# A change to a kernel

A Trainium2 kernel in raw Bass. Each change is traced through the code before it is run; then its result is given, and at the end why.

## The inputs

From the reference program:

~~~python
D_MODEL = 1024
BATCH = 1
SEQ = 512
DEPTH = 1
HEAD_DIM = 64
DIFF_HEADS = 8
DIFF_VDIM = 2 * HEAD_DIM
NSA_HEADS = 16
NSA_GROUPS = 4
NSA_HPG = NSA_HEADS // NSA_GROUPS
CMP_BLOCK = 32
CMP_STRIDE = 16
CMP_HIDDEN = 256
SEL_BLOCK = 64
SEL_TOP = 16
WINDOW = 512
FORCED_SCORE = 1e4
D_FF = 4 * D_MODEL
ROPE_THETA = 10000.0
EPS = 1e-6
Q_BLOCK = 128
DIFF_QK = DIFF_HEADS * 2 * HEAD_DIM
DIFF_V = DIFF_HEADS * DIFF_VDIM
NSA_Q = NSA_HEADS * HEAD_DIM
NSA_KV = NSA_GROUPS * HEAD_DIM
NSA_GATE = NSA_HEADS * 3
MERGE_GATE = 2 * D_MODEL
COLUMN_SPLITS = (DIFF_QK, DIFF_QK, DIFF_V, NSA_Q, NSA_KV, NSA_KV, NSA_KV, NSA_KV, NSA_KV, NSA_KV, NSA_GATE, MERGE_GATE)
D_IN = DIFF_QK * 2 + DIFF_V + NSA_Q + 6 * NSA_KV + NSA_GATE + MERGE_GATE
DEPTH_2 = 2
N_HEADS_A = D_MODEL // HEAD_DIM
WIDTH_A = N_HEADS_A * HEAD_DIM
N_Q_HEADS_B = D_MODEL // HEAD_DIM
N_KV_HEADS_B = 4
GROUP_B = N_Q_HEADS_B // N_KV_HEADS_B
WIDTH_B = N_Q_HEADS_B * HEAD_DIM
WINDOW_2 = 128
def setup_inputs(seed=0):
    out = dict(first_inputs(seed))
    for name, value in second_inputs(seed + 1).items():
        if name != "x":
            out[name + "_2"] = value
    return out
def setup_inputs(seed=0):
    import zlib
    import numpy as np
    out = dict(_drawn_inputs(seed))
    spreads = {}
    factors = {'ln_mix_g': 3.172,
     'diff_q_norm_g': 5.131,
     'diff_k_norm_g': 6.444,
     'diff_lambda_q1': 8.0,
     'diff_lambda_k2': 3.293,
     'diff_subln_g': 5.649,
     'nsa_q_norm_g': 8.0,
     'nsa_k_norm_g': 8.0,
     'cmp_pos_k': 8.0,
     'cmp_pos_v': 3.539,
     'ln_mlp_g': 3.121,
     'norm_a_g_2': 8.0,
     'b_forget_2': 8.0,
     'qnorm_a_g_2': 8.0,
     'knorm_a_g_2': 8.0,
     'kv_norm_g_2': 8.0,
     'knorm_b_g_2': 8.0,
     'norm_b_g_2': 8.0,
     'qnorm_b_g_2': 8.0,
     'sinks_2': 55.136}
    for name, (base, spread) in spreads.items():
        noise = np.random.default_rng([zlib.crc32(name.encode()), seed]).standard_normal(out[name].shape)
        drawn = base * np.exp(spread * noise) if base else spread * noise
        out[name] = __import__('jax').numpy.asarray(drawn.astype(out[name].dtype))
    for name, factor in factors.items():
        out[name] = (out[name] * factor).astype(out[name].dtype)
    return out
~~~

## The kernel

This version passes the check below. Parts that the changes do not touch are left out, as marked.

~~~python
from contextlib import ExitStack
import concourse.bass as bass
import numpy as np
from concourse import mybir
F32 = mybir.dt.float32
F32R = mybir.dt.float32r
BF16 = mybir.dt.bfloat16
I32 = mybir.dt.int32
ALU = mybir.AluOpType
ACT = mybir.ActivationFunctionType
AX = mybir.AxisListType
P = 128
S = 512
NT = S // P
D = 1024
KT = D // P
HD = 64
EPS = 1e-6
MASKED = -1e30
LAMBDA_INIT = 0.2
FF = 4096
CMP_BLOCK, CMP_STRIDE = 32, 16
# ... lines 23 to 26 left out
HI, LO = 0, 1
# ... lines 28 to 39 left out
UK = 4
def plan():
# ... lines 42 to 58 left out
    half = FF // 2
# ... lines 60 to 76 left out
    out, unit, group, normed, turned, relus, tables, freed = {}, 0, 0, 0, 0, 0, [], {"act": 0, "dve": 0}
    for name, groups in runs.items():
        out[name] = []
        for n, w, c, r, units, kind, src, then in groups:
# ... lines 81 to 98 left out
class Unit:
    def __init__(self, n, slot, half):
        self.n, self.slot, self.half = n, slot, half
    def after(self):
        return Unit(self.n + 1, 1 - self.slot, self.half + self.slot)
    def before(self):
        return Unit(self.n - 1, 1 - self.slot, self.half - 1 + self.slot)
    def first(self):
        return isinstance(self.n, int) and self.n < 2
class Attention:
    def __init__(self, name, units, stage=0, banded=False, lead=0, run=None):
        self.sink = int(name == "swa")
        self.name, self.units, self.stage, self.banded = name, units, stage, banded
        self.is_diff, self.is_nsa, self.is_fox, self.is_swa = (name == x for x in ("diff", "nsa", "fox", "swa"))
        self.lead, self.run, self.steps = lead, run, NT * units
# ... lines 114 to 118 left out
        return sum(self.width(x) + self.sink for x in range(t))
    def queries(self, j):
        return [t for t in range(NT) if self.first_key(t) <= j <= t]
# ... lines 122 to 134 stand in the diff
        return m + self.lead if 0 <= m and m + self.lead < SIDE_TILES else None
    def split_at(self, m):
        j = m - 2 + self.lead
        return j // 2 + 2 if j >= 0 and j % 2 == 0 and j // 2 < 4 else None
DIFF = Attention("diff", 8, 2)
NSA = Attention("nsa", 16, 3)
# ... lines 141 to 148 stand in the diff
    with ExitStack() as ctx:
        KB = 1024
        at = {"ht": 0, "raw": 32, "spl": 48, "qkv": 80, "mx": 128, "y": 144, "sc": 160}
        arena = ctx.enter_context(nc.sbuf_tensor("arena", [P, 188 * KB // 4], F32))
        base = nc.sbuf_base - 188 * KB
        def region(name, where, shape, dt=F32, plus=0):
            return nc.alloc_sbuf_tensor_at(name, [P, *shape], dt, offset=base + at[where] * KB + plus)
        def sb(name, shape, dt=F32):
            return ctx.enter_context(nc.sbuf_tensor(name, [P, *shape], dt))
        def sem(name):
            return ctx.enter_context(nc.semaphore(name))
# ... lines 160 to 163 left out
        QKV = region("qkv", "qkv", [NT, 3072])
# ... lines 165 to 171 left out
        SQ = region("sq", "sc", [NT, W])
        R2 = region("r2", "sc", [4, W], plus=8 * KB)
        STQ = region("stq", "sc", [2, NT, P])
        STV = region("stv", "sc", [2, NT, P], plus=4 * KB)
        QKT = region("qkt", "sc", [2, 2, 2, S], F32R, plus=8 * KB)
# ... lines 177 to 183 stand in the diff
        CREM = region("crem", "sc", [2, S], plus=12 * KB)
        TS = region("ts", "sc", [2, S], plus=8 * KB)
        RR8 = region("rr8", "sc", [P], plus=12 * KB)
        W1 = region("w1", "y", [16, CMP_HIDDEN])
        XK = region("xk", "sc", [16, GROUPS, N_CMP], plus=8 * KB)
        HID = region("hid", "sc", [2, GROUPS * N_CMP], plus=21 * KB)
        QC = region("qc", "sc", [KT, S])
# ... lines 191 to 197 stand in the diff
        GAIN = sb("gain", [len(SETS) + 1, HD])
        LNG, SUBG, LAM = sb("lng", [5, KT]), sb("subg", [1]), sb("lam", [4])
        LAMV = region("lamv", "sc", [4, HD], plus=27 * KB)
        SS, RT, XS = sb("ss", [NT * 8]), sb("rt", [NT * 8]), sb("xs", [4, NT])
        NM, LS, RR, RG = [sb(x, [2, 2, NT]) for x in ("nm", "ls", "rr", "rg")]
# ... lines 203 to 224 left out
        ONEB = sb("oneb", [2], BF16)
        XD = nc.dram_tensor("x_parked", [P, NT * D], F32).ap()
        CUMD = nc.dram_tensor("decay_sums", [1, 16 * 3 * S], BF16).ap()
        PS = ctx.enter_context(nc.psum_tensor("ps", [P, 8, 512], F32))
        SRC = {"ht": HT, "ys": YS, "uu": UU}
        ACC = {"mx": MX, "gg": GG}
        raw_full = [sem("raw_full0"), sem("raw_full1")]
        hi_done, lo_done, unit_used = sem("hi_done"), sem("lo_done"), sem("unit_used")
        freed = {"act": sem("freed_act"), "dve": sem("freed_dve")}
        loads, ln_in, consts, x_in = sem("loads"), sem("ln_in"), sem("consts"), [sem("x_in0"), sem("x_in1")]
        n_sq, n_red, n_ms, n_rt, n_rs, n_qs, n_rot, n_qc, n_done, tab = [sem(x) for x in (
            "n_sq", "n_red", "n_ms", "n_rt", "n_rs", "n_qs", "n_rot", "n_qc", "n_done", "tab")]
        x_part, x_res, x_sq, x_ms, x_rt, x_rs, x_n, x_tr, x_hi, x_lo = [sem(x) for x in (
            "x_part", "x_res", "x_sq", "x_ms", "x_rt", "x_rs", "x_n", "x_tr", "x_hi", "x_lo")]
        lam_d, small_act = sem("lam_d"), sem("small_act")
        nw_full, nw_zero, nw_hi, nw_lo, nw_used, nw_cm = [sem(x) for x in (
            "nw_full", "nw_zero", "nw_hi", "nw_lo", "nw_used", "nw_cm")]
        y_sq, y_mean, y_rt, y_ri, y_t, y_hi, y_lo = [sem(x) for x in (
            "y_sq", "y_mean", "y_rt", "y_ri", "y_t", "y_hi", "y_lo")]
        g_add, g_hi, g_lo = [sem(x) for x in ("g_add", "g_hi", "g_lo")]
        u_relu, u_sq, u_hi, u_lo = [sem(x) for x in ("u_relu", "u_sq", "u_hi", "u_lo")]
        f_link, f_tr, cum_out, fox_ck0, fox_ck1 = [sem(x) for x in (
            "f_link", "f_tr", "cum_out", "fox_ck0", "fox_ck1")]
        p_link, sink_in, out_done = [sem(x) for x in ("p_link", "sink_in", "out_done")]
        fox_ck = [fox_ck0, fox_ck1]
        A = {a.name: {k: sem(f"{a.name}_{k}") for k in (
# ... lines 251 to 253 left out
        BESIDE = {k: sem(f"beside_{k}") for k in (
            "tq", "tk", "th", "qt", "kt", "s", "mx", "e", "r", "scaled", "pt_tr", "pt_a", "pt_b", "v", "o",
            "tile", "kept", "silu", "gated")}
        A["fox"] = A["swa"] = BESIDE
        BEFORE = dict(tq=8, tk=8, th=16, qt=8, kt=8, s=64, mx=64, e=32, r=32, scaled=32, pt_tr=32, pt_a=32, pt_b=32,
# ... lines 259 to 264 stand in the diff
        q_tr, q_kept, q_s, q_link, q_e, q_n, q_pt, q_pc, q_o, q_y = [sem(x) for x in (
            "q_tr", "q_kept", "q_s", "q_link", "q_e", "q_n", "q_pt", "q_pc", "q_o", "q_y")]
        SOFTMAX = [(x, g) for g in range(2) for x in ("max", "less")]
# ... lines 268 to 286 left out
        NEXT_GROUP = [RUNS[r][0]["group"] for r in ("diff_in", "mlp", "fox_in", "swa_in")]
        SIDE = {a.name: RUNS[a.run][0] for a in (FOX, SWA)}
        TURNS = {a.name: a.turns() for a in (FOX, SWA)}
        def score_bank(a, s, h):
            return 4 * (1 - SIDE[a.name]["group"] % 2) + 2 * (s % 2) + h
# ... lines 292 to 299 stand in the diff
            return QKV[:, :, P * m:P * m + P]
        def by_tile(x):
            return x.rearrange("p (t n) -> p t n", n=P)
# ... lines 303 to 316 left out
        def _(sp):
# ... lines 318 to 333 left out
            def side_weights(a, j):
# ... lines 335 to 337 left out
                c = g["col"] + SIDE_W * j
                sp.dma_start(wide(RAW[:, n % 2]), I[g["weight"]][0][:, c:c + SIDE_W]
                             .rearrange("(k p) n -> p k n", p=P)).then_inc(raw_full[n % 2], 16)
# ... lines 341 to 348 stand in the diff
                    if not (isinstance(m.n, int) and m.n == 0):
                        sp.wait_ge(s["tk"], m.n)
                    for dst, src in pieces(m)[0]:
                        sp.dma_start(dst, src).then_inc(s["stage"], 16)
                def v(m):
# ... lines 354 to 356 left out
                    sp.dma_start(dst, src).then_inc(s[f"vstage{m.slot}"], 16)
# ... lines 358 to 371 left out
            sp.wait_ge(n_done, 4)
# ... lines 373 to 389 left out
            sp.wait_ge(n_done, 8)
# ... lines 391 to 409 left out
            sp.dma_start(XD, X[:].rearrange("p t n -> p (t n)")).then_inc(x_parked, 16)
            weights(RUNS["fox_in"], skip=4)
            sp.wait_ge(f_link, N_FORGET + 5)
            sp.dma_start(CUMD.rearrange("a (h s) -> (a h) s", s=3 * S), C3[0:16].rearrange("h c s -> h (c s)"))\
# ... lines 414 to 420 stand in the diff
            side_weights(FOX, 2)
            side_weights(FOX, 3)
# ... lines 423 to 442 left out
        def _(act):
# ... lines 444 to 447 left out
            def side_hi(n, part):
                if n not in SIDE_UNITS:
                    act.activation(SPL[:, n % 2, HI, 2 * part:2 * part + 2], RAW[:, n % 2, 2 * part:2 * part + 2],
                                   ACT.Copy).then_inc(hi_done, 1)
# ... lines 452 to 460 left out
            def split_hi(n, hold=()):
# ... lines 462 to 478 left out
                for k in range(2):
                    act.activation(SPL[:, n % 2, HI, 2 * k:2 * k + 2], RAW[:, n % 2, 2 * k:2 * k + 2],
                                   ACT.Copy).then_inc(hi_done, 1)
            def evict(g):
                then, b0 = g["then"], 4 * (g["group"] % 2)
                if then[0] == "relu2":
# ... lines 485 to 491 left out
                    for b in range(4):
                        act.wait_ge(u_sq, 4 * g["relus"] + b + 1)
                        act.activation(UU[:, HI, k0 + b], R2[:, b], ACT.Copy).then_inc(u_hi, 1)
# ... lines 495 to 529 left out
            def run(groups, hold=(), primed=False, follow=False, first=None, at={}, norm=0):
                units = [(g, u) for g in groups for u in range(g["units"])]
                start = units[0][0]["unit"]
                end = start + len(units) + (2 if follow else 0)
# ... lines 534 to 575 left out
            def attend(a):
# ... lines 577 to 588 left out
                def turned(m, j):
# ... lines 590 to 594 left out
                    act.activation(PT[odd][:, 0 if a.is_diff else idx % 2, 0:w], PS[:, 4 + odd, 0:w], ACT.Copy)\
                       .then_inc(s["pt_b" if odd else "pt_a"], 1)
                def high_qk(m, i):
# ... lines 598 to 600 left out
                    act.activation(QKT[:, m.slot, i, HI], PS[:, 7], ACT.Copy).then_inc(s["th"], 1)
# ... lines 602 to 625 left out
            def attend_beside(a):
# ... lines 627 to 643 left out
                def high(m, i):
                    if i:
                        act.wait_ge(*need(a, "tk", a.keys_of(m) + 1))
                    else:
# ... lines 648 to 656 stand in the diff
                    else:
                        act.wait_ge(*need(a, "tile", k // 2 + 1))
                    act.activation(MX[:, k], PS[:, turn_bank(a, SIDE_BANK)], ACT.Copy).then_inc(s["kept"], 1)
# ... lines 660 to 663 left out
                def split(m, part):
                    if a.split_at(m) is None:
                        return
                    n = g["unit"] + a.split_at(m)
                    act.wait_ge(raw_full[n % 2], 16 * (n // 2 + 1))
                    act.wait_ge(unit_used, n - 1)
                    side_hi(n, part)
                def silu(k):
                    act.activation(MX[:, k], MX[:, k], ACT.Silu).then_inc(s["silu"], 1)
# ... lines 673 to 702 stand in the diff
                s, base = A[a.name], 2 * KT if a.is_fox else 3 * KT
                g = SIDE[a.name]
                act.wait_ge(unit_used, g["unit"] + g["units"])
                for k in range(KT):
                    act.wait_ge(*need(a, "gated", k + 1))
                    act.activation(HT[:, HI, k], MX[:, k], ACT.Copy).then_inc(y_hi, 1)
# ... lines 709 to 714 left out
            def split_y():
                act.wait_ge(A["nsa"]["o"], NSA.units // 2)
                for k in range(KT):
                    act.activation(YS[:, HI, k], Y[:, k], ACT.Copy).then_inc(y_hi, 1)
            def sub_norm():
# ... lines 720 to 729 left out
                for k in range(KT):
                    act.wait_ge(y_t, k + 1)
                    act.activation(YS[:, HI, k], Y[:, k], ACT.Copy).then_inc(y_hi, 1)
# ... lines 733 to 741 left out
            def compressed():
                hidden(1)
                act.wait_ge(c_tr, 3)
                act.wait_ge(consts, 11)
# ... lines 746 to 754 left out
            def compressed_branch():
                act.wait_ge(c_vb, 1)
                for k in range(KT):
                    act.wait_ge(q_tr, k + 1)
                    act.activation(QC[:, k], PS[:, k], ACT.Copy).then_inc(q_kept, 1)
# ... lines 760 to 762 left out
                for g in range(GROUPS):
                    act.wait_ge(q_pt, g + 1)
                    act.activation(PC[:, g], PS[:, 4 + g], ACT.Copy).then_inc(q_pc, 1)
                for k in range(KT):
                    act.wait_ge(q_o, k + 1)
                    act.activation(Y[:, k], PS[:, k % 4], ACT.Copy).then_inc(q_y, 1)
# ... lines 769 to 775 left out
            act.wait_ge(consts, 10)
# ... lines 777 to 797 left out
        def _(dve):
# ... lines 799 to 853 left out
            def norm_one(g):
                if g["then"][0] != "norm":
                    return
                _, col, heads, name = g["then"]
# ... lines 858 to 877 left out
            def norm_two(g):
                if g["then"][0] != "norm":
                    return
                _, col, heads, name = g["then"]
# ... lines 882 to 937 left out
            def run(groups, primed=False, follow=False, first=None, at={}, norm=0):
                units = [(g, u) for g in groups for u in range(g["units"])]
                start = units[0][0]["unit"]
                end = start + len(units) + (2 if follow else 0)
# ... lines 942 to 994 left out
            def attend(a):
                s = A[a.name]
                def maxima(m, t):
                    idx = NT - 1 - t
                    w = a.width(t)
                    for h in range(2):
                        n = 8 * m.n + 2 * idx + h + 1
                        bank, top = PS[:, 2 * (idx % 2) + h], NM[:, m.slot, h, t:t + 1]
# ... lines 1003 to 1017 left out
                def turned(m, j):
# ... lines 1019 to 1024 left out
                    dve.tensor_copy(PT[1][:, idx % 2, 0:w], PS[:, 5, 0:w]).then_inc(s["pt_b"], 1)
                def low_qk(m, i):
                    dve.wait_ge(s["th"], 2 * m.n + i + 1)
                    dve.tensor_tensor(QKT[:, m.slot, i, LO], PS[:, 7], QKT[:, m.slot, i, HI].bitcast(F32), ALU.subtract)\
                       .then_inc(s["kt" if i else "qt"], 1)
# ... lines 1030 to 1074 left out
            def attend_beside(a):
                s, g, place = A[a.name], SIDE[a.name], TURNS[a.name]
                def maxima(n):
# ... lines 1078 to 1080 left out
                    for h in range(2):
                        bank = PS[:, score_bank(a, n, h)]
# ... lines 1083 to 1094 left out
                def turned(n):
                    w = a.width(NT - 1 - n % NT)
                    dve.wait_ge(*need(a, "pt_tr", n + 1))
                    reach(dve, *need(a, "v", n - 1))
                    dve.tensor_copy(PTS[1][:, n % 2, 0:w], PS[:, turn_bank(a, PT_BANK + 1), 0:w]).then_inc(s["pt_b"], 1)
# ... lines 1100 to 1111 stand in the diff
                for n in range(a.steps + 1):
# ... lines 1113 to 1128 stand in the diff
                    dve.wait_ge(y_hi, base + k + 1)
                    dve.tensor_tensor(HT[:, LO, k], MX[:, k], HT[:, HI, k].bitcast(F32), ALU.subtract).then_inc(y_lo, 1)
                for k in range(KT):
# ... lines 1132 to 1138 left out
            def narrow_lo(i, n):
                for half in range(2):
                    dve.wait_ge(nw_hi, 2 * i + half + 1)
                    dve.tensor_tensor(narrow_split(LO, half, n), NW[:, 4 * half:4 * half + 4, 0:n],
                                      narrow_split(HI, half, n).bitcast(F32), ALU.subtract).then_inc(nw_lo, 1)
            def low_y(c, src, k):
                dve.wait_ge(y_hi, KT * c + k + 1)
                dve.tensor_tensor(YS[:, LO, k], src[:, k], YS[:, HI, k].bitcast(F32), ALU.subtract).then_inc(y_lo, 1)
# ... lines 1147 to 1175 left out
            def decay_sums():
# ... lines 1177 to 1179 left out
                for i in range(3):
                    dve.wait_ge(f_link, N_FORGET + 2 * i)
                    dve.tensor_copy(C3[r, i], left).then_inc(f_link, 1)
                    if i < 2:
                        dve.wait_ge(f_link, N_FORGET + 2 * i + 1)
                        dve.tensor_tensor(CREM[r, i], left, C3[r, i], ALU.subtract).then_inc(f_link, 1)
# ... lines 1186 to 1243 left out
            def compressed_branch():
                dve.wait_ge(c_tr, 4)
                dve.tensor_tensor(VB[:], PS[:, 7].rearrange("p (g n) -> p g n", n=P),
                                  BLK[:].unsqueeze(1).to_broadcast([P, GROUPS, P]), ALU.mult).then_inc(c_vb, 1)
# ... lines 1248 to 1250 left out
                for step, g in SOFTMAX:
# ... lines 1252 to 1254 left out
                    by_tile = rcp.rearrange("p (t h) -> p t h", t=NT)
# ... lines 1256 to 1304 left out
            run(RUNS["swa_out"], primed=True, first=lambda: gated(SWA))
        @block.gpsimd
        def _(pool):
# ... lines 1308 to 1326 stand in the diff
            for b in range(2):
                small.append((GAIN[:, 3 + b], I["nsa_k_norm_g"][0, 1 + b:2 + b, :].partition_broadcast(P)))
            small.append((GAIN[:, 9], I["nsa_k_norm_g"][0, 0:1, :].partition_broadcast(P)))
            for i, nm in ((5, "qnorm_a_g_2"), (6, "knorm_a_g_2"), (8, "qnorm_b_g_2")):
                small.append((GAIN[:, i], I[nm][0:1, :].partition_broadcast(P)))
# ... lines 1332 to 1351 left out
            def norm_parts(g):
# ... lines 1353 to 1358 left out
                _, col, heads, name = g["then"]
# ... lines 1360 to 1362 left out
                if n:
                    pool.wait_ge(n_done, n)
# ... lines 1365 to 1380 left out
            def attend(a):
                s = A[a.name]
                def unit(m):
                    for idx in range(NT):
# ... lines 1385 to 1396 left out
                        for h in ((1,) if a.is_diff else (0, 1)):
                            p = PB[:, m.slot, h, o:o + w]
                            last = pool.tensor_tensor(p, p, RG[:, m.slot, h, t:t + 1].to_broadcast([P, w]), ALU.mult)
                        last.then_inc(s["scaled"], 1)
                with pool.Fori(0, a.units // 2) as i:
                    unit(Unit(2 * i, 0, i))
# ... lines 1403 to 1408 stand in the diff
                    w = a.width(t)
                    pool.wait_ge(*need(a, "r", n + 1))
                    for h in range(2):
                        p = PBS[a.name][n % 3][:, h, 0:w]
                        last = pool.tensor_tensor(p, p, RR[:, m % 2, h, t:t + 1].to_broadcast([P, w]), ALU.mult)
# ... lines 1414 to 1423 left out
            def sub_norm():
                for k in range(KT):
                    pool.wait_ge(y_hi, k + 1)
                    pool.tensor_tensor(YS[:, LO, k], Y[:, k], YS[:, HI, k].bitcast(F32), ALU.subtract).then_inc(y_lo, 1)
# ... lines 1428 to 1443 left out
        def _(pe):
            def product(g, u, k, b):
                src, b0, slot, kt, cols = SRC[g["src"]], 4 * (g["group"] % 2), u % 2, UK * u + k, slice(P * b, P * b + P)
# ... lines 1447 to 1460 left out
            def unit(g, u, n):
                for k in range(UK):
                    if k % 2 == 0:
                        pe.wait_ge(lo_done, 2 * n + k // 2 + 1)
                    if g["name"] in needs:
                        ready, base = needs[g["name"]]
                        kt = UK * u + k
                        pe.wait_ge(ready, base + (max(kt + 1, 4) if ready is x_lo else kt + 1))
# ... lines 1469 to 1471 left out
            def bank_free(g):
# ... lines 1473 to 1476 left out
                for a in (FOX, SWA):
                    s, side = A[a.name], SIDE[a.name]["group"]
# ... lines 1479 to 1544 left out
            def tokens_across(i):
# ... lines 1546 to 1549 left out
                for g in range(GROUPS):
                    b = c_bank(6 if i else 4) + g
                    src = QKV[:, :, 1024 + 256 * i + HD * g:1024 + 256 * i + HD * g + HD]
                    for t in range(NT):
                        n = P - (t == NT - 1)
                        pe.transpose(PS[0:HD, b, P * t + 1:P * t + 1 + n], src[0:n, t], IDF[0:n, 0:n])
                        last = pe.matmul(PS[HD:P, b, P * t:P * t + P], src[:, t], IDF[:], start=True, stop=True,
                                         skip_group_check=True)
                last.then_inc(c_tr, 1)
                pe.wait_ge(c_xk, 16 * (i + 1))
            def first_layer(i):
# ... lines 1561 to 1563 left out
                for m in range(2):
                    for k in range(16):
                        pe.wait_ge(c_xk, 16 * i + k + 1)
                        last = pe.matmul(PS[:, b, 124 * m:124 * m + 124], W1[:, k, P * m:P * m + P],
                                         XK[:, k].rearrange("p g n -> p (g n)"), start=(k == 0), stop=(k == 15),
                                         skip_group_check=True)
# ... lines 1570 to 1624 left out
            def norm_x(k, before):
# ... lines 1626 to 1629 left out
                def turn(kt, t):
                    return pe.transpose(PS[:, bank_of(k, kt), P * t:P * t + P], XN[:, t, P * kt:P * kt + P], IDF[:])
# ... lines 1632 to 1641 left out
            def attend(a):
                s = A[a.name]
                def scores_of(m, t):
# ... lines 1645 to 1656 left out
                    for h in range(2):
                        bank = PS[:, 2 * (idx % 2) + h]
                        pe.matmul(bank[:, w - P:w], IDB[:], CAUSAL[:], start=False, stop=True,
                                  skip_group_check=True).then_inc(s["s"], 1)
# ... lines 1661 to 1666 left out
                def turn_p(m, j):
# ... lines 1668 to 1670 left out
                    for h in ((0,) if a.is_diff else (0, 1)):
                        bank = PS[:, 4 + (idx % 2 if a.is_diff else h)]
# ... lines 1673 to 1676 left out
                def values_of(m, j):
                    idx = NT - 1 - j
                    copies(m, idx, 1)
                    if idx == 0:
                        pe.wait_ge(s[f"vstage{m.slot}"], 16 * (m.half + 1))
# ... lines 1682 to 1690 left out
                    else:
                        for h in range(2):
                            last = pe.matmul(PS[HD * h:HD * h + HD, 6, cols], STV[:, m.slot, j, 0:HD],
                                             PT[h][:, idx % 2, 0:w],
                                             start=(idx == 0 and not (a.is_nsa and m.slot)), stop=(idx == NT - 1),
                                             skip_group_check=True)
                    last.then_inc(s["v"], 1)
                def turn(m, i):
                    if i == 0:
                        pe.wait_ge(s["stage"], 16 * a.stage * (m.n + 1))
                        reach(pe, s["kt"], m.n)
                    else:
                        pe.wait_ge(s["qt"], m.n + 1)
                    for t in range(NT):
                        last = pe.transpose(PS[:, 7, P * t:P * t + P], STQ[:, i, t], IDF[:])
                    last.then_inc(s["tk" if i else "tq"], 1)
# ... lines 1707 to 1736 left out
            def attend_beside(a):
                s, g = A[a.name], SIDE[a.name]
                def scores_of(n):
                    m, i = divmod(n, NT)
                    t = NT - 1 - i
                    if i == 0:
# ... lines 1743 to 1749 stand in the diff
                        for h in range(2):
                            r = slice(HD * h, HD * h + HD)
# ... lines 1752 to 1771 stand in the diff
                                                PBS[a.name][n % 3][:, h, P * i:P * i + P], IDF[:])
                    last.then_inc(s["pt_tr"], 1)
                def values_of(n):
                    m, i = divmod(n, NT)
                    t = NT - 1 - i
                    pe.wait_ge(*need(a, "pt_a", n + 1))
                    pe.wait_ge(*need(a, "pt_b", n + 1))
                    if n == 0:
                        pe.wait_ge(*need(a, "qt", 2))
# ... lines 1781 to 1783 left out
                    for j in blocks:
                        o = P * (j - blocks[0])
                        for h in range(2):
                            v = 2048 + P * m + HD * h if a.is_fox else 1280 + HD * (m // 2)
                            last = pe.matmul(PS[HD * h:HD * h + HD, turn_bank(a, PV_BANK), P * t:P * t + P],
                                             QKV[:, j, v:v + HD], PTS[h][:, n % 2, o:o + P],
# ... lines 1790 to 1804 stand in the diff
                    n, cols = g["unit"] + k // 2, slice(P * (k % 2), P * (k % 2) + P)
                    for kt in range(first, end):
                        if kt % 4 == 0:
                            pe.wait_ge(lo_done, 2 * n + kt // 4 + 1)
                        for j, (x, y) in enumerate(((HI, HI), (HI, LO), (LO, HI))):
                            last = pe.matmul(PS[:, turn_bank(a, SIDE_BANK)], wide(SPL[:, n % 2, x])[:, kt, cols],
# ... lines 1811 to 1834 stand in the diff
                    if n + 1 < a.steps:
# ... lines 1836 to 1854 stand in the diff
            attend(DIFF)
            banks_left(DIFF)
# ... lines 1857 to 1866 left out
            pe.wait_ge(n_done, 8)
# ... lines 1868 to 1873 left out
            def forget_across():
                pe.wait_ge(freed["act"], RUNS["fox_in"][3]["freed"])
# ... lines 1876 to 1886 left out
def constants():
    half = HD // 2
    inv = np.float32(10000.0) ** (-np.arange(half, dtype=np.float32) / np.float32(half))
    ang = np.arange(S, dtype=np.float32)[:, None] * inv[None, :]
    by_tile = lambda x: np.ascontiguousarray(x.reshape(NT, P, half).transpose(1, 0, 2))
# ... lines 1892 to 1898 left out
    end = np.arange(32) * CMP_STRIDE + CMP_BLOCK - 1
    token = np.arange(NT)[None, :] * P + np.arange(P)[:, None]
    seen = (end[None, None, :] <= token[:, :, None]) & (np.arange(32) < N_CMP)
# ... lines 1902 to 1911 left out
    I = {name: nc.dram_tensor(name, a.shape, mybir.dt.from_np(a.dtype), kind="ExternalInput").ap()
         for name, a in arrays.items()}
# ... lines 1914 to 1916 left out
~~~

## The check

Each version is built for the chip and then run in the instruction-level simulator with its race detector on. The run must end, and the outputs must be finite and agree with the reference within bounds. A version can fail by a data race, a semaphore race, a deadlock, NaN or inf, wrong values, a read of memory that it has not written, or a refusal by the build. The simulator fills memory that was never written with NaN and refuses most reads of bytes that still belong to an earlier tile.

## Change 1, to the kernel above

~~~diff
--- before.py
+++ after.py
@@ -122,13 +122,17 @@
     def keys_of(self, m):
         return m // 2 if self.is_swa else m
     def turns(self):
-        order = [(0, 0), (0, 1), (1, 0)]
-        for m in range(self.units):
-            if m + 1 < self.units and self.new_keys(m + 1):
-                order.append((m + 1, 1))
-            if m + 2 < self.units:
-                order.append((m + 2, 0))
+        order = self.first_turns()
+        for m in range(2, self.units):
+            order += [(m, i) for i in range(2) if i == 0 or self.new_keys(m)]
         return {x: n for n, x in enumerate(order)}
+    def first_turns(self):
+        return [(m, i) for m in range(2) for i in range(2) if i == 0 or self.new_keys(m)]
+    def turn_with(self, n):
+        m, i = divmod(n, NT)
+        if i < 2 or m + 2 >= self.units or (i == 3 and not self.new_keys(m + 2)):
+            return None
+        return m + 2, i - 2
     def new_keys(self, m):
         return m % 2 == 0 if self.is_swa else True
     def tile_at(self, m):
@@ -141,8 +145,6 @@
 SIDE_TILES, SIDE_W = 8, 256
 FOX = Attention("fox", 8, lead=1, run="fox_side")
 SWA = Attention("swa", 8, banded=True, lead=2, run="swa_side")
-EARLY, LATE = 0, 1
-SIDE_KTS = {(0, LATE): (0, 2), (1, EARLY): (2, 4), (1, LATE): (4, 5), (2, EARLY): (5, 7), (2, LATE): (7, 8)}
 def program(nc, I, out):
     RUNS = plan()
     LAST = {a: [g for r in RUNS.values() for g in r if g["by"] == a][-1]["freed"] for a in ("act", "dve")}
@@ -177,7 +179,7 @@
         PT = [region("pt0", "sc", [2, S], plus=24 * KB),
               region("pt1", "spl", [2, S], plus=28 * KB)]
         PTS = [region("pts0", "sc", [2, S], plus=24 * KB), region("pts1", "sc", [2, S])]
-        CK3 = region("ck3", "sc", [2, 2, S], BF16, plus=4 * KB)
+        CK = region("ck", "y", [2, S], BF16, plus=12 * KB)
         PBS = {"fox": [region(f"pbf{i}", "y", [2, S], plus=4 * KB * i) for i in range(3)],
                "swa": [region(f"pbs{i}", "qkv", [2, S], plus=6 * KB + 12 * KB * i) for i in range(3)]}
         C3 = region("c3", "sc", [3, S], BF16, plus=8 * KB)
@@ -191,7 +193,8 @@
         CP = region("cp", "sc", [GROUPS, NT, 4, 32], plus=16 * KB)
         PC = region("pc", "sc", [GROUPS, S], plus=16 * KB)
         IDF, IDB = sb("idf", [P]), sb("idb", [P], BF16)
-        CAUSAL, BAND = sb("causal", [P], BF16), sb("band", [P], BF16)
+        CAUSAL = sb("causal", [P], BF16)
+        ID64, CAUSAL64, BAND64 = [sb(x, [2, P], BF16) for x in ("id64", "causal64", "band64")]
         ONES = sb("ones", [P])
         COS, SIN = sb("cos", [NT, HD // 2]), sb("sin", [NT, HD // 2])
         CT, ST = sb("ct", [2, NT, HD]), sb("st", [2, NT, HD])
@@ -259,6 +262,7 @@
                       v=32, o=8, tile=4, kept=8, silu=8, gated=8)
         def need(a, k, n):
             return BESIDE[k], n + (BEFORE[k] if a.is_swa else 0)
+        ck_zero = sem("ck_zero")
         x_parked, x_back = sem("x_parked"), sem("x_back")
         c_tr, c_xk, c_hid, c_gelu, c_out, c_link, c_root, c_kb, c_vb, w1_full = [sem(x) for x in (
             "c_tr", "c_xk", "c_hid", "c_gelu", "c_out", "c_link", "c_root", "c_kb", "c_vb", "w1_full")]
@@ -292,8 +296,13 @@
         def turn_bank(a, n):
             return 4 * (SIDE[a.name]["group"] % 2) + n
         PT_BANK, PV_BANK, SIDE_BANK = 0, 2, 3
-        def first_bank(m, i):
-            return SIDE_BANK if (m, i) not in ((0, 0), (0, 1), (1, 0)) else 2 * m + i
+        def turned_at(a, m, i):
+            if m < 2:
+                return by_tile(PS[:, turn_bank(a, 2 * m + i)])
+            b = turn_bank(a, PT_BANK)
+            return PS[:, b:b + 2, 256:512]
+        def turned_to(m, slot, i, half):
+            return by_tile(QKT[:, slot, i, half]) if m < 2 else QKT[:, slot, i, half].rearrange("p (b n) -> p b n", b=2)
         def wide(x):
             return x.rearrange("p k (b n) -> p (k b) n", n=SIDE_W)
         def kept_output(m):
@@ -341,8 +350,10 @@
             def decays(m):
                 if m >= 2:
                     sp.wait_ge(*need(FOX, "s", 8 * (m - 1)))
-                sp.dma_start(CK3[0:3, m % 2], CUMD[:, 6 * S * m:6 * S * m + 6 * S]
-                             .rearrange("a (h c s) -> (a c) h s", h=2, c=3)).then_inc(fox_ck[m % 2], 16)
+                for h in range(2):
+                    o = 3 * S * (2 * m + h)
+                    sp.dma_start(CK[HD * h:HD * h + 3, m % 2], CUMD[:, o:o + 3 * S].rearrange("a (c s) -> (a c) s", c=3))\
+                      .then_inc(fox_ck[m % 2], 16)
             def stage_units(a, pieces):
                 s = A[a.name]
                 def qk(m):
@@ -414,7 +425,7 @@
               .then_inc(cum_out, 16)
             side_weights(FOX, 0)
             sp.wait_ge(cum_out, 16)
-            sp.wait_ge(n_done, RUNS["fox_in"][4]["normed"] + 1)
+            sp.wait_ge(ck_zero, 1)
             decays(0)
             decays(1)
             side_weights(FOX, 1)
@@ -648,9 +659,9 @@
                         act.wait_ge(*need(a, "tq", m + 1))
                     if m >= 2:
                         act.wait_ge(*need(a, "s", 8 * (m - 1)))
+                        act.wait_ge(*need(a, "pt_b", NT * (m - 2) + 3 + i))
                     slot = (a.keys_of(m) if i else m) % 2
-                    act.activation(QKT[:, slot, i, HI], PS[:, turn_bank(a, first_bank(m, i))], ACT.Copy)\
-                       .then_inc(s["th"], 1)
+                    act.activation(turned_to(m, slot, i, HI), turned_at(a, m, i), ACT.Copy).then_inc(s["th"], 1)
                 def keep_tile(k):
                     if k % 2:
                         act.wait_ge(unit_used, g["unit"] + k // 2 + 1)
@@ -673,30 +684,28 @@
                 if a.is_fox:
                     act.wait_ge(cum_out, 16)
                     act.wait_ge(x_parked, 16)
-                for m, i in ((0, 0), (0, 1), (1, 0)):
+                for m, i in a.first_turns():
                     high(m, i)
                 for k in range(a.lead):
                     keep_tile(k)
                 exps(0)
                 for n in range(a.steps + 2):
                     m, i = divmod(n, NT)
+                    if i == 0 and a.tile_at(m - 1) is not None:
+                        keep_tile(a.tile_at(m - 1))
                     if n + 1 < a.steps:
                         exps(n + 1)
                     if i == 1 and m:
                         keep(m - 1)
-                    if i == 0 and m + 1 < a.units and a.new_keys(m + 1):
-                        high(m + 1, 1)
-                    if i == 3 and a.tile_at(m) is not None:
-                        keep_tile(a.tile_at(m))
                     if 1 <= n <= a.steps:
                         turned(n - 1)
+                        if a.turn_with(n - 1):
+                            high(*a.turn_with(n - 1))
                     if n >= a.steps:
                         silu(2 * (n - a.steps))
                         silu(2 * (n - a.steps) + 1)
-                    if i == 3 and m + 2 < a.units:
-                        high(m + 2, 0)
-                    if i in (0, 2):
-                        split(m, i // 2)
+                    if i in (1, 2):
+                        split(m, i - 1)
                 for k in range(4, KT):
                     silu(k)
             def gated_hi(a):
@@ -1100,12 +1109,12 @@
                 def low(m, i):
                     dve.wait_ge(*need(a, "th", place[m, i] + 1))
                     slot = (a.keys_of(m) if i else m) % 2
-                    dve.tensor_tensor(QKT[:, slot, i, LO], PS[:, turn_bank(a, first_bank(m, i))],
-                                      QKT[:, slot, i, HI].bitcast(F32), ALU.subtract).then_inc(s["kt" if i else "qt"], 1)
+                    dve.tensor_tensor(turned_to(m, slot, i, LO), turned_at(a, m, i), turned_to(m, slot, i, HI).bitcast(F32),
+                                      ALU.subtract).then_inc(s["kt" if i else "qt"], 1)
                 def split(m, part):
                     if a.split_at(m) is not None:
                         side_lo(g["unit"] + a.split_at(m), part)
-                for m, i in ((0, 0), (0, 1), (1, 0)):
+                for m, i in a.first_turns():
                     low(m, i)
                 maxima(0)
                 norms(0)
@@ -1113,16 +1122,14 @@
                     m, i = divmod(n, NT)
                     if n + 1 < a.steps:
                         maxima(n + 1)
-                    if i == 0 and m + 1 < a.units and a.new_keys(m + 1):
-                        low(m + 1, 1)
-                    if i in (0, 2):
-                        split(m, i // 2)
                     if n >= 1:
                         turned(n - 1)
                     if n + 1 < a.steps:
                         norms(n + 1)
-                    if i == 3 and m + 2 < a.units:
-                        low(m + 2, 0)
+                    if n >= 1 and a.turn_with(n - 1):
+                        low(*a.turn_with(n - 1))
+                    if i in (1, 2):
+                        split(m, i - 1)
             def gated(a):
                 s, base = A[a.name], 2 * KT if a.is_fox else 3 * KT
                 def low(k):
@@ -1308,19 +1315,30 @@
             pool.memset(IDF[:], 0.0).then_inc(consts, 1)
             pool.memset(IDB[:], 0.0).then_inc(consts, 1)
             pool.memset(CAUSAL[:], 0.0).then_inc(consts, 1)
-            pool.memset(BAND[:], 0.0).then_inc(consts, 1)
-            pool.wait_ge(consts, 4)
+            pool.memset(ID64[:], 0.0)
+            pool.memset(BAND64[:], 0.0).then_inc(consts, 1)
+            pool.memset(CAUSAL64[:], 0.0).then_inc(consts, 1)
+            pool.wait_ge(consts, 5)
             for m in (IDF, IDB):
                 pool.affine_select(out=m[:], in_=m[:], compare_op=ALU.not_equal, fill=1.0, base=0,
                                    pattern=[[-1, P]], channel_multiplier=1).then_inc(consts, 1)
             pool.affine_select(out=CAUSAL[:], in_=CAUSAL[:], compare_op=ALU.is_ge, fill=MASKED, base=0,
                                pattern=[[-1, P]], channel_multiplier=1).then_inc(consts, 1)
-            pool.affine_select(out=BAND[:], in_=BAND[:], compare_op=ALU.is_ge, fill=MASKED, base=-1,
-                               pattern=[[1, P]], channel_multiplier=-1).then_inc(consts, 1)
             pool.memset(ONES[:], 1.0 / P).then_inc(consts, 1)
             pool.memset(EPSC[:], EPS).then_inc(consts, 1)
             pool.memset(KBD[:], 0.0).then_inc(consts, 1)
             pool.memset(ONEB[:], 1.0).then_inc(consts, 1)
+            for h in range(2):
+                r = slice(HD * h, HD * h + HD)
+                pool.wait_ge(consts, 12 + h)
+                pool.affine_select(out=ID64[r], in_=ID64[r], compare_op=ALU.not_equal, fill=1.0, base=0,
+                                   pattern=[[HD, 2], [-1, P]], channel_multiplier=1)
+                pool.affine_select(out=CAUSAL64[r], in_=CAUSAL64[r], compare_op=ALU.is_ge, fill=MASKED, base=0,
+                                   pattern=[[HD, 2], [-1, P]], channel_multiplier=1)
+                last = pool.affine_select(out=BAND64[r], in_=BAND64[r], compare_op=ALU.is_ge, fill=MASKED, base=-1,
+                                          pattern=[[-HD, 2], [1, P]], channel_multiplier=-1)
+                last.then_inc(consts, 1)
+            pool.wait_ge(consts, 14)
             small = []
             for i, nm in enumerate(("diff_q_norm_g", "diff_k_norm_g", "nsa_q_norm_g")):
                 small.append((GAIN[:, i], I[nm][0:1, :].partition_broadcast(P)))
@@ -1403,6 +1421,9 @@
                     unit(Unit(2 * i + 1, 1, i))
             def attend_beside(a):
                 s = A[a.name]
+                if a.is_fox:
+                    pool.wait_ge(x_parked, 16)
+                    pool.memset(CK[:], 0.0).then_inc(ck_zero, 1)
                 for n in range(a.steps):
                     m, i = divmod(n, NT)
                     t = NT - 1 - i
@@ -1743,7 +1764,7 @@
                         pe.wait_ge(*need(a, "qt", m + 1))
                         pe.wait_ge(*need(a, "kt", a.keys_of(m) + 1))
                         if a.is_fox:
-                            pe.wait_ge(fox_ck[m % 2], 16 * (m // 2 + 1))
+                            pe.wait_ge(fox_ck[m % 2], 32 * (m // 2 + 1))
                     reach(pe, *need(a, "e", n - 1))
                     w = a.width(t)
                     for j, (x, y) in enumerate(((HI, HI), (HI, LO), (LO, HI))):
@@ -1752,20 +1773,35 @@
                             pe.matmul(PS[:, score_bank(a, n, h), 0:w], QKT[r, m % 2, 0, x, P * t:P * t + P],
                                       QKT[r, a.keys_of(m) % 2, 1, y, P * a.first_key(t):P * t + P],
                                       start=(j == 0), stop=False, skip_group_check=True)
-                    for h in range(2):
-                        bank = PS[:, score_bank(a, n, h)]
-                        if a.is_fox:
-                            pe.matmul(bank[:, 0:w], ONEB[0:3, 0:1].to_broadcast([3, P]), CK3[0:3, m % 2, h, 0:w],
+                    if a.is_fox:
+                        for h in range(2):
+                            r = slice(HD * h, HD * h + HD)
+                            pe.matmul(PS[:, score_bank(a, n, h), 0:w], ONEB[r, 0:1].to_broadcast([HD, P]), CK[r, m % 2, 0:w],
                                       start=False, stop=False, skip_group_check=True)
-                        if a.banded and t:
-                            pe.matmul(bank[:, 0:P], IDB[:], BAND[:], start=False, stop=False, skip_group_check=True)
-                        pe.matmul(bank[:, w - P:w], IDB[:], CAUSAL[:], start=False, stop=True,
-                                  skip_group_check=True).then_inc(s["s"], 1)
+                    if a.banded and t:
+                        add_mask(n, BAND64, 0, False)
+                    add_mask(n, CAUSAL64, w - P, True)
+                def add_mask(n, mask, col, last):
+                    for j in range(2):
+                        for h in range(2):
+                            r = slice(HD * h, HD * h + HD)
+                            done = pe.matmul(PS[:, score_bank(a, n, h), col:col + P], ID64[r, j], mask[r, j], start=False,
+                                             stop=last and j == 1, skip_group_check=True)
+                            if last and j:
+                                done.then_inc(s["s"], 1)
                 def turn_p(n):
                     t = NT - 1 - n % NT
                     pe.wait_ge(*need(a, "scaled", n + 1))
                     reach(pe, *need(a, "pt_a", n))
                     reach(pe, *need(a, "pt_b", n))
+                    if n and a.turn_with(n - 1):
+                        before, i = a.turn_with(n - 1)
+                        if i:
+                            pe.wait_ge(*need(a, "kt", a.keys_of(before) + 1))
+                        else:
+                            pe.wait_ge(*need(a, "qt", before + 1))
+                    if a.turn_with(n):
+                        turn(*a.turn_with(n))
                     for h in range(2):
                         for i in range(a.width(t) // P):
                             last = pe.transpose(PS[:, turn_bank(a, PT_BANK + h), P * i:P * i + P],
@@ -1790,15 +1826,16 @@
                                              start=(j == blocks[0]), stop=(j == t), skip_group_check=True)
                     last.then_inc(s["v"], 1)
                 def turn(m, i):
-                    bank = turn_bank(a, first_bank(m, i))
                     for t in range(NT):
+                        bank, col = (turn_bank(a, 2 * m + i), P * t) if m < 2 else (
+                            turn_bank(a, PT_BANK + t // 2), 256 + P * (t % 2))
                         if i == 0 or a.is_fox:
                             c = 1024 * i + P * m
-                            last = pe.transpose(PS[:, bank, P * t:P * t + P], QKV[:, t, c:c + P], IDF[:])
+                            last = pe.transpose(PS[:, bank, col:col + P], QKV[:, t, c:c + P], IDF[:])
                             continue
                         k = QKV[:, t, 1024 + HD * a.keys_of(m):1024 + HD * a.keys_of(m) + HD]
-                        pe.transpose(PS[0:HD, bank, P * t:P * t + P], k, IDF[:])
-                        last = pe.matmul(PS[HD:P, bank, P * t:P * t + P], k, IDF[:], start=True, stop=True,
+                        pe.transpose(PS[0:HD, bank, col:col + P], k, IDF[:])
+                        last = pe.matmul(PS[HD:P, bank, col:col + P], k, IDF[:], start=True, stop=True,
                                          skip_group_check=True)
                     last.then_inc(s["tk" if i else "tq"], 1)
                 def side(k, first, end):
@@ -1811,24 +1848,25 @@
                                              HT[:, y, kt], start=(kt == 0 and j == 0), stop=(kt == KT - 1 and j == 2))
                     if end == KT:
                         last.then_inc(unit_used if k % 2 else s["tile"], 1)
-                def part(m, i, when):
-                    if a.tile_at(m) is None or (i, when) not in SIDE_KTS:
+                def part(m, i):
+                    k = a.tile_at(m)
+                    if k is None:
                         return
-                    first, end = SIDE_KTS[i, when]
-                    if first == 0:
-                        pe.wait_ge(*need(a, "kept", a.tile_at(m)))
-                        pe.wait_ge(*need(a, "qt", min(m + 2, a.units)))
-                        pe.wait_ge(*need(a, "kt", a.keys_of(min(m + 1, a.units - 1)) + 1))
-                    side(a.tile_at(m), first, end)
+                    if i == 0:
+                        pe.wait_ge(*need(a, "kept", k))
+                    side(k, 2 * i, 2 * i + 2)
                 last_in = RUNS["fox_in" if a.is_fox else "swa_in"]
                 pe.wait_ge(freed["act"], last_in[-2]["freed"])
                 pe.wait_ge(n_done, last_in[4 if a.is_fox else 1]["normed"] + 1)
-                for m, i in ((0, 0), (0, 1), (1, 0)):
+                for m, i in a.first_turns():
                     turn(m, i)
                 for k in range(a.lead):
+                    if k == 0 and a.new_keys(1):
+                        pe.wait_ge(*need(a, "kt", 2))
                     reach(pe, *need(a, "kept", k))
                     side(k, 0, KT)
                 pe.wait_ge(freed["act"], last_in[-1]["freed"])
+                pe.wait_ge(consts, 14)
                 scores_of(0)
                 for n in range(a.steps + 2):
                     m, i = divmod(n, NT)
@@ -1836,19 +1874,9 @@
                         scores_of(n + 1)
                     if n >= 2:
                         values_of(n - 2)
-                    if i == 0 and m + 1 < a.units and a.new_keys(m + 1):
-                        pe.wait_ge(*need(a, "qt", m + 2))
-                        pe.wait_ge(*need(a, "kept", min(m + a.lead, SIDE_TILES)))
-                        if a.is_swa:
-                            pe.wait_ge(n_done, last_in[2]["normed"] + 1)
-                        turn(m + 1, 1)
-                    part(m, i, EARLY)
                     if 1 <= n <= a.steps:
                         turn_p(n - 1)
-                    part(m, i, LATE)
-                    if i == 3 and m + 2 < a.units:
-                        pe.wait_ge(*need(a, "kept", min(m + a.lead + 1, SIDE_TILES)))
-                        turn(m + 2, 0)
+                    part(m, i)
             norm_x(0, None)
             run(RUNS["diff_in"])
             pe.wait_ge(freed["act"], 8)
~~~

### Trace

1. Inventory, in diff order.
- `turns()`: the order becomes (0,0),(0,1),(1,0),(1,1) if new, then q and k per unit. `first_turns` and `turn_with` are new.
- `EARLY/LATE/SIDE_KTS` are removed.
- `CK3` (sc+4K) becomes `CK` (y+12K, [2,S] bf16, 2 KiB).
- `BAND` goes; `ID64, CAUSAL64, BAND64` arrive, 512 B each.
- New semaphore `ck_zero`. `turned_at/turned_to` put later turns in columns 256:512 of the two PT banks.
- `decays`: two DMAs, 32 counts per unit. SP's `n_done` wait becomes `ck_zero`.
- ACT and DVE: new places for `high/low`, `keep_tile`, `split`.
- Pool: constants run to 14 counts; memset of CK.
- PE: masks by 64-row halves, turns inside `turn_p`, two kts per `part`, the SWA wait on `n_done` removed.

2. Constants. Memsets with increments: IDF, IDB, CAUSAL, BAND64, CAUSAL64 = 5. Three selects make 8, ONES 9, EPSC 10, KBD 11, ONEB 12, the two halves 14. The visible waits `consts, 10` and `consts, 11` keep their meaning. Is ID64's memset, which has no increment, finished before its select? The Trainium skill (GPSIMD reference) has each core finish its share of N before starting N+1, and completion needs all eight cores. `pool.wait_ge(consts, 5)` therefore also covers ID64, which comes before BAND64. PE's `wait_ge(consts, 14)` covers all three selects of each half, because the increment is on the last.

3. Mask values. ID64 at local row p, block j is 1 where p+64j-c=0. CAUSAL64 keeps p+64j-c>=0. BAND64 keeps c-p-64j-1>=0. Summing j=0,1 of ID64[r,j].T @ mask[r,j] gives rows 0..63, then 64..127: the old 128x128 mask. For h=1 this needs the channel index to count from the slice's start; the Trainium skill does not say, and both halves are written with the same base on that reading. This stays a small risk.
Each bank h is now written only by row group h, in QKT, CK and mask products alike, which fits the rule against different row tiles in one bank. `s` rises only at j=1, last mask: two per step, 64 per attention, equal to `BEFORE`.

4. CK. PBS fox takes y+0..12K, CK y+12..14K, and y has 16K. X's place is left out; the memset waits `x_parked`. SP waits `ck_zero`, then writes rows 0..2 and 64..66. Rows 3..63 and 67..127 stay zero, so the 64-row product with ones adds just the three terms. Source offset 3S(2m+h): m=0 gives 0 and 3S; m=7 gives 42S and 45S, inside 48S. The wait for m=0,1 is 32, for m=2 it is 64, each time the full total. Can DMAs of m and m+2 mix on one semaphore? `decays(m)` waits s>=8(m-1), after the scores of unit m-2, which themselves waited on fox_ck. Closed. The reload of X is left out; PBS's last reads are PE work later than any CK read.

5. First turns. Fox: banks 0,1,2,3 of the side group. Bank 3 is also SIDE_BANK: `wait_ge(kt, 2)` stands before side(0). Bank 2 is PV: `values_of(0)` waits qt 2. Banks 0,1: `scores_of(0)` waits qt 1 and kt 1 before `turn_p(0)`. SWA has no (1,1), so bank 3 is free, and `new_keys(1)` is false.

6. Later turns. Step i=2 has fox width 256 and i=3 has 128; SWA's band gives at most two blocks. PT columns end at 256, and turns use 256:512. Token t goes to bank t//2, column 256+128(t%2); `(b n)`, b=2 gives target column 128t. Correct.

7. Does a reader collide with PE in these banks? Take n=2: `turn_p(2)` waits pt_a 2 and pt_b 2, turns (2,0), then transposes P into the same banks. tq rises before those transposes. `high(2,0)`, however, also waits pt_b `4*0+3+0`=3, which is DVE's copy after pt_tr 3; PE is done writing and DVE is done reading. ACT's own pt_a copy comes before it. DVE's `low` waits th. The next PE write, `turn_p(3)`, waits pt_a 3, pt_b 3 and qt 3. `turn_p(4)` waits kt 3 for fox. SWA unit 1, n=7: no key turn, and qt was already waited on at n=7 for the turn of n=6, so n=8 needs nothing. No collision remains.

8. QKT reuse: `high(2,*)` waits s>=8, the scores of unit 0. Turn (2,0) sits in PE iteration 3, and `scores_of(3)` was issued in iteration 2. Unit 2's values are needed by `scores_of(8)` in iteration 7; its key low comes in DVE iteration 4. `th` order (2,0),(2,1),(3,0) matches `place`.

9. Deadlock over one iteration n. PE: scores(n+1) needs exps(n-1), values(n-2) needs turned(n-2), turn_p(n-1) needs norms(n-1) and the low of iteration n-1. ACT: exps(n+1), turned(n-1), then high waits pt_b n. DVE supplies pt_b n in `turned(n-1)` before norms(n+1) and `low`. norms needs ACT's exps, already earlier. No cycle. Last trips: `turn_with` is None for units 6 and 7, so th ends at 16 for fox.

10. Side tiles. `part(m,0..3)` covers kts 0..7. Fox m=0, k=1: kept>=1 from the lead tile. m=1, k=2: kept 2 comes from ACT `keep_tile(1)` at iteration 4, after PE iteration 3. Last: m=6, k=7, kept at iteration 28, before silu at 32. The split of fox m=1 waits unit_used of side unit 0, met by tile 1 at PE iteration 3; ACT reaches it at iteration 5. Tile 4 needs it at m=3.

11. Removed SWA wait `n_done, last_in[2]`. Could turn (4,0) read unnormalised q? It sits in `turn_p(10)`, behind `scaled` 11 from Pool, itself behind DVE's r. Both engines run `attend_beside` after the visible norm functions' input run; the call sites are left out. DVE is a strict FIFO, and Pool's cores keep their own order. If the norms precede, as their shape indicates, the wait was redundant; (0,*) and (1,0) keep the wait on group 1, and later turns all sit behind `scaled`.

12. SBUF grows by 1536-256=1280 bytes; the full total cannot be formed from the printed lines. ACT and DVE now read two PSUM banks in one instruction; the Trainium skill's advanced details page says TRN2 allows this.

13. Weighing. No certain fault was found. The riskiest access is ACT's `high` reading both PT banks just after PE writes them; `act.wait_ge(*need(a, "pt_b", NT * (m - 2) + 3 + i))`, with PE's qt/kt waits in `turn_p`, closes it. What remains is the dropped SWA `n_done` wait, a race if the norms run late, and the channel base of the upper-half selects. The forecast is a pass.

Verdict before the run: it passes the check (chance of passing: 80 in 100).

### Result

The version passed the check.

## Why change 1 passed

A near version failed with a data race:

~~~text
RaceCondition: Serialization hazard (Pool instruction with Q7 core 4 reading SBUF partitions 64-79 then Pool instruction with Q7 core 0 reading SBUF partitions 64-79): the earlier instruction is Pool instruction #14 and engine Pool is only synchronized with Pool instructions through #10 when the current instruction issues; two Q7 cores both reading, or both writing, the same 16 SBUF partitions at the same time can corrupt data and hang the Pool engine (seen on trn2 hardware). Make the Pool engine wait for the earlier instruction's completion before it issues the current one.
Earlier instruction:
[cut]
~~~

From that version to this one (the hunks that bear on the fault; 3 others are left out):

~~~diff
--- before.py
+++ after.py
@@ -1317,7 +1317,7 @@
             pool.memset(CAUSAL[:], 0.0).then_inc(consts, 1)
             pool.memset(ID64[:], 0.0)
-            pool.memset(CAUSAL64[:], 0.0)
             pool.memset(BAND64[:], 0.0).then_inc(consts, 1)
-            pool.wait_ge(consts, 4)
+            pool.memset(CAUSAL64[:], 0.0).then_inc(consts, 1)
+            pool.wait_ge(consts, 5)
             for m in (IDF, IDB):
                 pool.affine_select(out=m[:], in_=m[:], compare_op=ALU.not_equal, fill=1.0, base=0,
@@ -1325,6 +1325,11 @@
             pool.affine_select(out=CAUSAL[:], in_=CAUSAL[:], compare_op=ALU.is_ge, fill=MASKED, base=0,
                                pattern=[[-1, P]], channel_multiplier=1).then_inc(consts, 1)
+            pool.memset(ONES[:], 1.0 / P).then_inc(consts, 1)
+            pool.memset(EPSC[:], EPS).then_inc(consts, 1)
+            pool.memset(KBD[:], 0.0).then_inc(consts, 1)
+            pool.memset(ONEB[:], 1.0).then_inc(consts, 1)
             for h in range(2):
                 r = slice(HD * h, HD * h + HD)
+                pool.wait_ge(consts, 12 + h)
                 pool.affine_select(out=ID64[r], in_=ID64[r], compare_op=ALU.not_equal, fill=1.0, base=0,
                                    pattern=[[HD, 2], [-1, P]], channel_multiplier=1)
@@ -1333,9 +1338,6 @@
                 last = pool.affine_select(out=BAND64[r], in_=BAND64[r], compare_op=ALU.is_ge, fill=MASKED, base=-1,
                                           pattern=[[-HD, 2], [1, P]], channel_multiplier=-1)
-            last.then_inc(consts, 1)
-            pool.memset(ONES[:], 1.0 / P).then_inc(consts, 1)
-            pool.memset(EPSC[:], EPS).then_inc(consts, 1)
-            pool.memset(KBD[:], 0.0).then_inc(consts, 1)
-            pool.memset(ONEB[:], 1.0).then_inc(consts, 1)
+                last.then_inc(consts, 1)
+            pool.wait_ge(consts, 14)
             small = []
             for i, nm in enumerate(("diff_q_norm_g", "diff_k_norm_g", "nsa_q_norm_g")):
~~~

The change could most easily have broken in Pool's start-up code. `ID64[r]`, `CAUSAL64[r]` and `BAND64[r]` with h=1 start at partition 64, so Q7 core 0 serves partitions 64-79. In a full-height instruction core 4 serves them. The deciding rule comes from the message: two Q7 cores reading, or both writing, the same 16 partitions need a completion wait between them. The GPSIMD page adds that consecutive Pool instructions are not a barrier between cores.

The near version waited only on `consts, 4`, then issued the IDF, IDB and CAUSAL selects and went straight into the half-height ones. The message names core 4, then core 0, on 64-79, with Pool synchronized through #10 and the earlier instruction #14. That pair is likely the full-height CAUSAL select and the h=1 ID64 select, since h=0 selects use only cores 0 to 3.

Here twelve increments precede the loop: five memsets, three selects, four memsets. `pool.wait_ge(consts, 12 + h)` at h=0 therefore drains every full-height instruction first. At h=1 it also waits for the lower-half selects. `pool.wait_ge(consts, 14)` drains the upper half before later Pool work. In the near version the ONES memset followed that half unwaited; this pair was not run to a report.

On a chip. No chip run of this version is shown, and a pass in the simulator leaves that open.

The trace in hindsight. The step that came nearest to deciding was 2: its counts 5, 8, 12 and 14 recount correctly, and its increment on the last select is right. It used the waits only for memset completion and PE's read, and did not ask which Q7 core serves partitions 64-79 in a half-height select, so the main risk was left unexamined. Step 3 guessed that the channel index counts from the slice's start; the matching values settle that for the simulator. Step 11 rested on left-out call sites; the clean race check settles its doubt about the removed SWA `n_done` wait for the simulated run. Steps 7 and 9 recount correctly for the moved turns.

To carry over. When Pool instructions starting at a nonzero partition are mixed with full-height ones, map each Q7 core from the operand's start and check for a completion wait wherever different cores meet the same 16 partitions, both before and after.
